# A change to a kernel

A Trainium2 kernel in raw Bass. Each change is traced through the code before it is run; then its result is given, and at the end why.

## The inputs

From the reference program:

~~~python
D_MODEL = 1024
BATCH = 1
SEQ = 2048
DEPTH = 2
DEC_BATCH = 8
DEC_SEQ = 4
PAST_LEN = 2048
PAGE_SIZE = 128
A_HEADS = 8
A_KV_HEADS = 2
A_GROUP = A_HEADS // A_KV_HEADS
A_HEAD_DIM = 64
WINDOW = 128
A_ROT_DIM = A_HEAD_DIM // 4
ROPE_THETA_A = 500000.0
B_HEADS = 4
B_DK = 128
B_DV = 128
RET_CHUNK = 128
ROPE_THETA_B = 10000.0
EPS = 1e-6
A_WIDTH = A_HEADS * A_HEAD_DIM
A_KV_WIDTH = A_KV_HEADS * A_HEAD_DIM
B_QK_WIDTH = B_HEADS * B_DK
B_V_WIDTH = B_HEADS * B_DV
MIX_WIDTH = A_WIDTH + B_V_WIDTH
SPLITS = (A_WIDTH, A_KV_WIDTH, A_KV_WIDTH, A_WIDTH, B_QK_WIDTH, B_QK_WIDTH, B_V_WIDTH, B_V_WIDTH)
IN_WIDTH = A_WIDTH + 2 * A_KV_WIDTH + A_WIDTH + 2 * B_QK_WIDTH + 2 * B_V_WIDTH
kernel_name = 'hymba_swa_sink_retention_step'
_drawn_inputs = setup_inputs
def setup_inputs(seed: int = 0) -> dict:
    key = jax.random.key(seed)
    ks = jax.random.split(key, 11)
    w_buf = min(WINDOW, PAST_LEN)
    f32 = jnp.float32
    return {
        'x_prompt': jax.random.normal(ks[0], (BATCH, SEQ, D_MODEL), f32),
        'x_sample': jax.random.normal(ks[1], (DEC_BATCH, DEC_SEQ, D_MODEL), f32),
        'cache_swa_k': jax.random.normal(ks[2], (DEPTH, DEC_BATCH, w_buf, A_KV_HEADS, A_HEAD_DIM), f32),
        'cache_swa_v': jax.random.normal(ks[3], (DEPTH, DEC_BATCH, w_buf, A_KV_HEADS, A_HEAD_DIM), f32),
        'state_ret': 0.5 * jax.random.normal(ks[4], (DEPTH, DEC_BATCH, B_HEADS, B_DK, B_DV), f32),
        'w_in': jax.random.normal(ks[5], (DEPTH, D_MODEL, IN_WIDTH), f32) * (D_MODEL ** -0.5),
        'w_out': jax.random.normal(ks[6], (DEPTH, MIX_WIDTH, D_MODEL), f32) * (MIX_WIDTH ** -0.5),
        'norm_g': 1.0 + 0.02 * jax.random.normal(ks[7], (DEPTH, D_MODEL), f32),
        'q_norm_g': 1.0 + 0.02 * jax.random.normal(ks[8], (DEPTH, A_HEAD_DIM), f32),
        'k_norm_g': 1.0 + 0.02 * jax.random.normal(ks[9], (DEPTH, A_HEAD_DIM), f32),
        'sinks': 0.5 * jax.random.normal(ks[10], (DEPTH, A_HEADS), f32),
    }
def setup_inputs(seed=0):
    import zlib
    import numpy as np
    out = dict(_drawn_inputs(seed))
    spreads = {}
    factors = {'q_norm_g': 8.0, 'sinks': 47.389}
    for name, (base, spread) in spreads.items():
        noise = np.random.default_rng([zlib.crc32(name.encode()), seed]).standard_normal(out[name].shape)
        drawn = base * np.exp(spread * noise) if base else spread * noise
        out[name] = jnp.asarray(drawn.astype(out[name].dtype))
    for name, factor in factors.items():
        out[name] = (out[name] * factor).astype(out[name].dtype)
    return out
~~~

## The kernel

This version passes the check below. Parts that the changes do not touch are left out, as marked.

~~~python
import concourse.bass as bass
from concourse import mybir
from contextlib import ExitStack
F32 = mybir.dt.float32
F16 = mybir.dt.float16
BF16 = mybir.dt.bfloat16
I32 = mybir.dt.int32
U16 = mybir.dt.uint16
ALU = mybir.AluOpType
ACT = mybir.ActivationFunctionType
AX = mybir.AxisListType
D_MODEL, SEQ, DEPTH, DEC_BATCH, DEC_SEQ, PAST = 1024, 2048, 2, 8, 4, 2048
# ... lines 13 to 18 left out
KT = D_MODEL // P
TILES = SEQ // P
STEPS = TILES + 1
NS = DEC_BATCH * DEC_SEQ
ROWS = SEQ + NS
A_W, KV_W, B_W = A_HEADS * A_DIM, A_KV * A_DIM, B_HEADS * DK
IN_W = 2 * A_W + 2 * KV_W + 4 * B_W
MIX_W = A_W + B_W
N_A = 2 * A_W + 2 * KV_W
N_B = 4 * 2 * DK
N_O = D_MODEL
SHIFT = 512
H_SCALE = 2.0 ** 10
TOP = 2.0 ** -14
TINY = 1e-30
NEG = -3e38
QK_TOP = 2.0 ** 11
P_TOP = 2.0 ** 14
V_DOWN = 2.0 ** -19
GAIN_MIN = 2.0 ** -40
# ... lines 39 to 44 stand in the diff
PIECES = 9 * TILES + 4
APIECE0 = {"A": 0, "B0": 3 * STEPS, "B1": 4 * STEPS}
APIECES = 5 * STEPS
MIX_OUT = (26, 25)
MIX_OUT0 = {"A": (0, 0), "B0": (9, 8), "B1": (17, 17)}
KEYS = DEC_BATCH * WINDOW
def lam(h):
    return 1.0 - 2.0 ** (-5.0 - h)
def bfloat16_bits(x):
    import numpy as np
    return (np.ascontiguousarray(x, dtype=np.float32).view(np.uint32) >> 16).astype(np.uint16)
def constants():
    import numpy as np
    f = np.float32
    c = {}
    pos = np.arange(SEQ)
    ps = PAST + np.arange(NS) % DEC_SEQ
    for name, theta, half in (("a", 500000.0, ROT // 2), ("b", 10000.0, DK // 2)):
# ... lines 63 to 98 left out
    cols[:NS, 24:32] = bs[:, None] == np.arange(DEC_BATCH)[None, :]
    c["decay"], c["decay_s"], c["cols"] = dec.astype(f), decs.astype(f), cols.astype(f)
    c["ident"] = np.eye(P, dtype=f)
    return c
class Step:
    def __init__(self, c, i=0, at=0):
        self.v, self.half, self.par = c + 2 * i, c // 2 + i, c % 2
        self.fixed = isinstance(i, int)
        self.sample = self.fixed and c == at
        self.first = self.fixed and c == (1 if at == 0 else 0)
        self.rows = NS if self.sample else P
        self.tile = self.v - 1 if not self.fixed or c > at else c
        self.col = SEQ if self.sample else self.tile * P
        self.c, self.i, self.at = c, i, at
    def __add__(self, d):
        return Step(self.c + d, self.i, self.at)
    def __sub__(self, d):
        return Step(self.c - d, self.i, self.at)
# ... lines 117 to 122 stand in the diff
    def __init__(self, eng, sem, links, times):
        self.eng, self.sem, self.links, self.base, self.n = eng, sem, links, times * links, 0
    def __call__(self, ins):
        self.n += 1
        ins.then_inc(self.sem, 1)
        self.eng.wait_ge(self.sem, self.base + self.n)
    def end(self, unwaited=0):
        assert self.n + unwaited == self.links, (self.n, self.links)
def early(c, i=0):
    s = Step(c, 2 * i)
    s.ring, s.turn = c % 4, c // 4 + i
    return s
def trunk(nc, x_prompt, x_sample, cache_k, cache_v, state_ret, w_in, w_out, norm_g, q_g, k_g, sinks,
          rope_ap, rope_as, rope_bp, rope_bs, mask_a, mask_s, decay, decay_s, cols, ident,
          y_p, y_s, nk_p, nv_p, nst_p, nk_s, nv_s, nst_s, mixed):
    with ExitStack() as ctx:
        def sb(name, shape, dt=F32):
            return ctx.enter_context(nc.sbuf_tensor(name, shape, dt))
        def sem(name):
            return ctx.enter_context(nc.semaphore(name))
        hT = sb("hT", [P, 2, KT, ROWS], F16)
        w_a = sb("w_a", [P, SHIFT + KT * N_A])
        w_b = sb("w_b", [P, SHIFT + KT * N_B])
# ... lines 146 to 154 left out
        g_all = sb("g_all", [P, DEPTH, KT])
# ... lines 156 to 161 left out
        ones = sb("ones", [P, KT])
        g_cur = sb("g_cur", [P, KT])
        w_mx, w_m1, w_am, w_q, w_s, w_gs = (sb(n, [P, m]) for n, m in (
            ("w_mx", KT), ("w_m1", 1), ("w_am", 1), ("w_q", 1), ("w_s", 1), ("w_gs", KT)))
        cs = {k: sb(f"cs_{k}", [P, 8]) for k in ("A", "B0", "B1", "O")}
# ... lines 167 to 170 left out
        xss, xms, xy, xt = (sb(n, [P, m]) for n, m in (("xss", 2), ("xms", 2), ("xy", 4), ("xt", 2)))
# ... lines 172 to 199 left out
        mT = tuple(r2[:, o:o + 1024].bitcast(F16).rearrange("p (e n) -> p e n", e=2 * KT) for o in (2336, 1312))
        mTs = r2[:, 0:256].bitcast(F16).rearrange("p (e n) -> p e n", e=2 * KT)
        mh = tuple(r2[:, o:o + 1024].bitcast(F16).rearrange("p (e n) -> p e n", e=2) for o in (3360, 288))
# ... lines 203 to 211 left out
        pe_piece, act_piece, dve_piece = sem("pe_piece"), sem("act_piece"), sem("dve_piece")
# ... lines 213 to 231 left out
        o_tm = (sem("mixedT_landed0"), sem("mixedT_landed1"))
        x_hi, x_lo = sem("x_hi"), sem("x_lo")
        h_sq, h_rs, h_xn, h_t, h_hi, h_lo = (sem(n) for n in (
            "h_squares", "h_rstd", "h_normed", "h_transposed", "h_hi", "h_lo"))
# ... lines 236 to 239 left out
        ch_ou, ch_p, ch_h = sem("chain_o_unscale"), sem("chain_prologue"), sem("chain_h")
# ... lines 241 to 243 left out
        SLOT = {"A": w_a, "B0": w_b, "B1": w_a, "O": w_b}
        WIDTH = {"A": N_A, "B0": N_B, "B1": N_B, "O": N_O}
        CH = {"A": CH_A, "B0": CH_2, "B1": CH_2, "O": CH_2}
        def hb(ph):
            return int(ph[1])
        def an(L, s):
            return L * STEPS + s.v
        def bn(ph, L, s):
            return (L * 2 + hb(ph)) * STEPS + s.v
        def hn(L, s):
            return (L + 1) * STEPS + s.v
        def tn(L, s):
            return L * TILES + s.v - 1
        def pro(L):
            return isinstance(L, int) and L < 0
        def h_banks(s):
            return XX if s.par else (TK, S0)
        def mT_of(s):
            if s.sample:
# ... lines 263 to 269 stand in the diff
            return xn if s.par else xn2
        def wn(L, kind):
            return L * 4 + BLOCKS.index(kind)
        def lpar(ph, s):
            return (s.par + 1) % 2 if ph == "B0" else s.par
        def mix_count(ph, L, s):
            p = lpar(ph, s)
            return L * MIX_OUT[p] + MIX_OUT0[ph][p] + s.half + 1
        def piece(ph, L, s, p):
            if s.sample:
                return L * PIECES + PIECE0[ph] + 2 * s.at
            n = 3 if ph == "A" else 2
            if s.fixed and s.c < s.at:
                return L * PIECES + PIECE0[ph] + s.c * n + p
            return L * PIECES + PIECE0[ph] + 1 - n + s.v * n + p
        def bank(ph, s, p):
            if s.sample:
                return PP[PIECE0[ph] % 2]
            if ph == "A":
                return PP[(s.par + p) % 2]
            return PP[(PIECE0[ph] + p + (0 if s.fixed and s.c < s.at else 1)) % 2]
        def quarter(ph, j):
            return PP[PIECE0[ph] % 2][j * NS:(j + 1) * NS, :]
# ... lines 293 to 300 left out
        def raw(kind, k, c=None):
            c0, n = (0, WIDTH[kind]) if c is None else CH[kind][c]
            return SLOT[kind][:, run(SHIFT + k * WIDTH[kind] + c0, n)]
        W_CHUNKS = {b: KT * len(CH[b]) for b in BLOCKS}
        def wparts(L, kind, k=KT, c=0):
            before = sum(W_CHUNKS[b] for b in BLOCKS[:BLOCKS.index(kind)])
            return L * sum(W_CHUNKS.values()) + before + k * len(CH[kind]) + c
        def hcols(s):
            return slice(s.col, s.col + s.rows) if s.fixed else bass.ds(s.col, P)
# ... lines 310 to 314 left out
        def load_weights(eng, kind, layer):
# ... lines 316 to 320 left out
            for k in range(KT):
# ... lines 322 to 337 left out
        def _(pe):
            def proj(ph, L, s, p, k0, k1):
# ... lines 340 to 342 left out
                if k0 == 0:
                    pe.wait_ge(dve_piece, j)
                    if ph == "O" and p == 0:
                        pe.wait_ge(o_tm[s.par], mt_count(L, s) + 16)
                    if ph == "A" and p == 0:
                        pe.wait_ge(h_lo, 16 * (L * STEPS + s.v + 1))
                for k in range(k0, k1):
                    for part, wpart in ((0, 0), (0, 1), (1, 0)):
                        if ph == "O":
                            lhs = mT_of(s)[:, part * KT + k, 0:s.rows]
                        else:
                            lhs = hT[:, part, k, hcols(s)]
                        last = nc.tensor.matmul(
                            out[0:s.rows, 0:n], lhs, w16(ph, k, p, wpart),
                            start=(k == 0 and part == 0 and wpart == 0),
                            stop=(k == KT - 1 and part == 1))
                if k1 == KT:
                    last.then_inc(pe_piece, 1)
            def proj_sample(ph, L):
                s = Step(0) if ph == "A" else mid(SAMPLE_AT)
                j0 = piece(ph, L, s, 0)
                pe.wait_ge(dve_piece, j0 + 1 if ph == "A" else j0)
                if ph == "O":
                    pe.wait_ge(o_tm[s.par], mt_count(L, s) + 16)
                if ph == "A":
                    pe.wait_ge(h_lo, 16 * (L * STEPS + SAMPLE_AT + 1))
                for k in range(KT):
                    for part, wpart in ((0, 0), (0, 1), (1, 0)):
                        lhs = mTs[:, part * KT + k, :] if ph == "O" else hT[:, part, k, SEQ:SEQ + NS]
# ... lines 372 to 375 left out
                        for j, w in enumerate(cols):
                            last = nc.tensor.matmul(
                                quarter(ph, j)[:, 0:CH_A[j][1] if ph == "A" else 256], lhs, w,
                                start=(k == 0 and part == 0 and wpart == 0),
                                stop=(k == KT - 1 and part == 1))
# ... lines 381 to 410 left out
            def a_S(L, s, g):
# ... lines 412 to 426 left out
                else:
                    for i in range(2):
                        h = 2 * g + i
                        for q, kT in ((0, kT_hi), (0, kT_lo), (1, kT_hi)):
                            for kv in range(A_KV):
                                d = slice(kv * A_DIM, (kv + 1) * A_DIM)
                                last = nc.tensor.matmul(SS[kv][:, i * 256:(i + 1) * 256],
                                                        qT16[d, q, h * P:(h + 1) * P],
                                                        kT[d, :, :].rearrange("p b t -> p (b t)"),
                                                        start=(q == 0 and kT is kT_hi), stop=(q == 1))
# ... lines 437 to 478 left out
            def b_ST(ph, L, s):
                r = s.rows
                if s.fixed and s.c == s.at + 1:
# ... lines 482 to 520 left out
            def tr8(src, banks, r):
                for k in range(KT):
# ... lines 523 to 525 left out
            def h_T(s):
                if not (s.fixed and s.c < 2):
# ... lines 528 to 530 left out
            def step2(ph, L, s, f):
                for p in range(2):
                    for half in range(2):
                        proj(ph, L, s, p, half * KT // 2, (half + 1) * KT // 2)
                        for work in f[2 * p + half]:
                            work()
            def a_step(L, s, f):
                q = KT // 4
                proj("A", L, s, 0, 0, 3 * q)
                f[0]()
                proj("A", L, s, 0, 3 * q, KT)
                proj("A", L, s, 1, 0, KT // 2)
                f[1]()
                proj("A", L, s, 1, KT // 2, KT)
# ... lines 545 to 547 left out
                proj("A", L, s, 2, 3 * q, KT)
# ... lines 549 to 580 left out
            with pe.Fori(0, (STEPS - 3) // 2) as i:
# ... lines 582 to 584 left out
            def layer(L, last):
                E, F = Step(STEPS - 1), mid(STEPS - 1)
                T0, T1, S, T2 = (mid(c) for c in range(4))
# ... lines 588 to 593 left out
                with pe.Fori(0, (STEPS - 3) // 2) as i:
# ... lines 595 to 607 left out
                for ph in ("B0", "B1"):
# ... lines 609 to 614 left out
                    step2(ph, L, T2, [
                        [lambda: b_ST(ph, L, T1)],
                        [lambda: b_OS(ph, L, T1), lambda: b_T(ph, L, S)],
                        [lambda: b_ST(ph, L, S)],
                        [lambda: b_OS(ph, L, S)]])
                    step2(ph, L, mid(4), b_work(ph, L, mid(4)))
                    with pe.Fori(0, (STEPS - 5) // 2 - hb(ph)) as i:
                        for c in (5, 6):
                            step2(ph, L, mid(c, i), b_work(ph, L, mid(c, i)))
# ... lines 624 to 630 left out
                pe.wait_ge(w_lo, wparts(L, "O"))
                step2("O", L, T0, [[lambda: b_ST("B1", L, F)], [lambda: b_OS("B1", L, F)], [], []])
                step2("O", L, T1, none)
                proj_sample("O", L)
                with pe.Fori(0, (STEPS - 3) // 2) as i:
                    for c in (3, 4):
                        step2("O", L, mid(c, i), none)
            with pe.Fori(0, DEPTH - 1) as L:
                layer(L, False)
            layer(DEPTH - 1, True)
        @block.vector
        def _(v):
            V = nc.vector
            def rsqrt(ch, x, y, t):
                ch(V.tensor_scalar(y.bitcast(I32), x.bitcast(I32), 1, None, ALU.logical_shift_right))
                V.tensor_scalar(x, x, -0.5, None, ALU.mult)
                ch(V.tensor_scalar(y.bitcast(I32), y.bitcast(I32), -1.0, MAGIC, ALU.mult, ALU.add))
                for _ in range(NEWTON):
# ... lines 649 to 656 stand in the diff
                if k == KT - 1:
                    last.then_inc(ch_wm, 1)
            def w_top(L, kind):
                n = 2 * wn(L, kind)
                v.wait_ge(ch_wm, n + 1)
                V.tensor_tensor(w_mx[:, :], w_mx[:, :], ones[:, :] if kind == "O" else g_cur[:, :],
                                ALU.mult).then_inc(ch_wm, 1)
                v.wait_ge(ch_wm, n + 2)
                V.tensor_reduce(w_m1[:, :], w_mx[:, :], AX.X, ALU.max,
                                apply_absolute_value=True).then_inc(w_max, 1)
            def w_low(L, kind, k, c):
                v.wait_ge(w_hi, wparts(L, kind, k, c) + 1)
                V.scalar_tensor_tensor(out=w16(kind, k, c, 1), in0=raw(kind, k, c), scalar=w_gs[:, run(k, 1)],
                                       in1=w16(kind, k, c, 0), op0=ALU.mult, op1=ALU.subtract).then_inc(w_lo, 1)
            def w_scale(L, kind):
                ch = Chain(v, ch_ws, 4, wn(L, kind))
                v.wait_ge(w_all, wn(L, kind) + 1)
                ch(V.tensor_scalar(w_q[:, :], w_am[:, :], TOP, TINY, ALU.mult, ALU.max))
# ... lines 675 to 693 left out
            def a_land_q(L, s):
# ... lines 695 to 700 left out
                g = qk_g[0:r, 0, :].unsqueeze(1).broadcast_to([r, A_HEADS, A_DIM])
                last = V.scalar_tensor_tensor(out=q, in0=src, scalar=cs["A"][0:r, 0:1], in1=g, op0=ALU.mult,
                                              op1=ALU.mult)
                if not s.sample:
                    last.then_inc(dve_piece, 1)
                V.tensor_reduce(ss[0:r, 0:8], sq[0:r, 0:A_W].rearrange("p (h d) -> p h d", d=A_DIM),
                                AX.X, ALU.add)
            def a_land_k(L, s):
                r, b = s.rows, s.par
                ch = Chain(v, ch_an, 4 + RSQRT_LINKS, an(L, s))
# ... lines 711 to 714 left out
                g = qk_g[0:r, 1, :].unsqueeze(1).broadcast_to([r, A_KV, A_DIM])
                last = V.scalar_tensor_tensor(out=k, in0=src, scalar=cs["A"][0:r, 0:1], in1=g, op0=ALU.mult,
                                              op1=ALU.mult)
                if not s.sample:
                    last.then_inc(dve_piece, 1)
                ch(V.tensor_reduce(ss[0:r, 8:10], sq[0:r, A_W:A_W + KV_W].rearrange("p (h d) -> p h d", d=A_DIM),
                                   AX.X, ALU.add))
                ch(V.tensor_scalar(ss[0:r, :], ss[0:r, :], 1.0 / A_DIM, EPS, ALU.mult, ALU.add))
                y = rs[0:r, b, :]
                rsqrt(ch, ss[0:r, :], y, rt[0:r, :])
                return ch
            def a_rotate(L, s, ch):
                r, b, y = s.rows, s.par, rs[0:s.rows, s.par, :]
                x = land[0:r, b, 0:A_W + KV_W].rearrange("p (h d) -> p h d", d=A_DIM)
                ch(V.tensor_tensor(x, x, y.unsqueeze(2).broadcast_to([r, A_HEADS + A_KV, A_DIM]), ALU.mult))
                tab = t_ras[0:r, :, :] if s.sample else (
                    t_rap[:, s.tile, :, :] if s.fixed else
# ... lines 732 to 735 left out
                cos = tab[:, 0, :].unsqueeze(1).broadcast_to([r, n, half])
                sin = tab[:, 1, :].unsqueeze(1).broadcast_to([r, n, half])
# ... lines 738 to 742 left out
                V.tensor_tensor(xb, rp1[0:r, :, 1, :], rp2[0:r, :, 0, :], ALU.add).then_inc(a_qk, 1)
# ... lines 744 to 750 left out
            def gate(ph, L, s, p, n, col):
                r, b = s.rows, lpar(ph, s)
                v.wait_ge(act_piece, apiece(ph, L, s, 2) + 1)
                th = land[0:r, b, col:col + n]
# ... lines 755 to 758 left out
                V.scalar_tensor_tensor(out=th, in0=th, scalar=1.0, in1=src,
                                       op0=ALU.add, op1=ALU.mult).then_inc(dve_piece, 1)
            def a_vcopy(L, s):
# ... lines 762 to 764 left out
                ch = Chain(v, ch_v, 1, tn(L, s))
# ... lines 766 to 779 left out
            def a_softmax(L, s, g):
                n = 2 * an(L, s) + g
                ch = Chain(v, ch_asm, 3, 2 * L + g) if s.sample else Chain(v, ch_asp, 2, 2 * tn(L, s) + g)
                alone(v, a_s, n + 1)
                if s.sample:
                    parts = ((S0[:, :], 0, 512), (S1[:, :], 512, 512), (TK[:, 0:NS], KEYS, NS))
                    for q, (src, o, w) in enumerate(parts):
                        last = V.tensor_tensor_reduce(
                            out=prob[:, o:o + w], in0=src, in1=t_ms[:, o:o + w].bitcast(BF16), scale=1.0,
                            scalar=-3e38,
                            op0=ALU.add, op1=ALU.max, accum_out=mr[:, g, q:q + 1])
# ... lines 791 to 794 left out
                    V.tensor_tensor(sd[:, g, 0:1], nm[:, g, 0:1], sks[:, g:g + 1], ALU.add).then_inc(a_sm, 1)
                else:
                    m = t_ma[:, 2 if s.first else s.par, :].bitcast(BF16)
                    for h in range(A_GROUP):
                        last = V.tensor_tensor_reduce(
                            out=prob[:, h * 256:(h + 1) * 256], in0=SS[h // 2][:, (h % 2) * 256:(h % 2) * 256 + 256],
                            in1=m, scale=1.0, scalar=-3e38, op0=ALU.add, op1=ALU.max,
# ... lines 802 to 806 left out
                    V.tensor_tensor(sd[:, g, :], nm[:, g, :], sk[:, gs], ALU.add).then_inc(a_sm, 1)
                ch.end()
            def a_mix(L, s, g):
                n, b = 2 * an(L, s) + g, s.par
                ch = Chain(v, ch_amx, 3, n)
                w = 1 if s.sample else A_GROUP
                v.wait_ge(a_ex, n + 1)
                ch(V.tensor_tensor(rr[:, g, 0:w], rsum[:, g, 0:w], es[:, g, 0:w], ALU.add))
# ... lines 815 to 841 left out
            def b_rope(ph, L, s):
                r, b = s.rows, lpar(ph, s)
                v.wait_ge(pe_piece, piece(ph, L, s, 0) + 1)
                tab = t_rbs[0:r, :, :] if s.sample else (
                    t_rbp[:, s.tile, :, :] if s.fixed else
                    t_rbp[:, bass.ds(s.tile, 1), :, :].rearrange("p o c d -> p (o c) d"))
                if s.sample:
                    for j in range(2):
                        src = quarter(ph, j)[:, 0:256].rearrange("p (g d) -> p g d", d=DK // 2)
                        for out, i in ((t1, 0), (t2, 1)):
                            last = V.scalar_tensor_tensor(
                                out=out[0:r, j * 256:(j + 1) * 256].rearrange("p (g d) -> p g d", d=DK // 2), in0=src,
                                scalar=cs[ph][0:r, 0:1],
                                in1=tab[:, i, :].unsqueeze(1).broadcast_to([r, 4, DK // 2]),
# ... lines 856 to 858 left out
                else:
                    src = bank(ph, s, 0)[0:r, :].rearrange("p (g d) -> p g d", d=DK // 2)
                    for out, i in ((t1, 0), (t2, 1)):
                        last = V.scalar_tensor_tensor(
                            out=out[0:r, :].rearrange("p (g d) -> p g d", d=DK // 2), in0=src,
                            scalar=cs[ph][0:r, 0:1], in1=tab[:, i, :].unsqueeze(1).broadcast_to([r, 8, DK // 2]),
                            op0=ALU.mult, op1=ALU.mult)
                    last.then_inc(dve_piece, 1)
                    v.wait_ge(dve_piece, piece(ph, L, s, 0) + 2)
# ... lines 868 to 870 left out
                V.tensor_tensor(o[:, :, 1, :], a[:, :, 1, :], c[:, :, 0, :], ALU.add).then_inc(b_qk, 1)
# ... lines 872 to 881 left out
            def b_vbd(ph, L, s):
                v.wait_ge(act_piece, apiece(ph, L, s, 1) + 1)
                b = lpar(ph, s)
                for h in range(2):
                    x = vd[0:NS, b, h * P:(h + 1) * P].unsqueeze(1).broadcast_to([NS, DEC_BATCH, P])
                    m = t_cols[0:NS, 24:32].unsqueeze(2).broadcast_to([NS, DEC_BATCH, P])
                    last = V.tensor_tensor(vbd[0:NS, h, :, :], x, m, ALU.mult)
                last.then_inc(b_vb, 1)
            def b_state(ph, L, s):
                v.wait_ge(b_o, bn(ph, L, s) + 1)
                st, h0 = state, 2 * hb(ph)
                if s.sample:
                    for h in range(2):
                        for q, bk in enumerate(((S1, X0), (X1, S0))[h]):
                            x = stS[:, h, 4 * q:4 * q + 4, :]
                            last = V.scalar_tensor_tensor(out=x, in0=x, scalar=lam(h0 + h) ** DEC_SEQ,
                                                          in1=bk[:, :].rearrange("p (b v) -> p b v", v=DV),
                                                          op0=ALU.mult, op1=ALU.add)
# ... lines 900 to 903 left out
                else:
                    for h in range(2):
                        x = st[:, h * P:(h + 1) * P]
                        last = V.scalar_tensor_tensor(out=x, in0=x, scalar=lam(h0 + h) ** P,
                                                      in1=S1[:, h * P:(h + 1) * P], op0=ALU.mult, op1=ALU.add)
                    last.then_inc(b_su, 1)
            def b_mix(ph, L, s):
                r, n, b = s.rows, bn(ph, L, s), lpar(ph, s)
                ch = Chain(v, ch_bo, 4 + RSQRT_LINKS, n)
# ... lines 913 to 915 left out
                ch(V.tensor_scalar(oms[0:r, :], oms[0:r, :], EPS, None, ALU.add))
                rsqrt(ch, oms[0:r, :], oy[0:r, :], ot[0:r, :])
# ... lines 918 to 927 left out
            def o_scale(L, s):
                r, b = s.rows, s.par
                ch = Chain(v, ch_om, 2, L * STEPS + s.v)
# ... lines 931 to 935 left out
            def o_unscale(L, s):
                r, b = s.rows, s.par
                ch = Chain(v, ch_ou, 1, L * STEPS + s.v)
# ... lines 939 to 954 left out
                    last = V.tensor_tensor(hT[:, 1, 4 * q:4 * q + 4, hcols(s)], src,
                                           hT[:, 0, 4 * q:4 * q + 4, hcols(s)], ALU.subtract)
                last.then_inc(h_lo, 16)
            def o_add(L, s, p):
                r, b = s.rows, s.par
                v.wait_ge(pe_piece, piece("O", L, s, p) + 1)
                if p == 0:
                    v.wait_ge(x_ld[b], 16 * (L * (9 - b) + s.half + 1))
                if s.sample:
                    for j in range(2 * p, 2 * p + 2):
                        x = xt_[0:r, b, j * 256:(j + 1) * 256]
                        last = V.scalar_tensor_tensor(out=x, in0=quarter("O", j)[:, 0:256], scalar=mdd[0:r, b:b + 1],
                                                      in1=x, op0=ALU.mult, op1=ALU.add)
                    if p == 1:
                        last.then_inc(dve_piece, 1)
                    return
                x = xt_[0:r, b, p * 512:(p + 1) * 512]
                V.scalar_tensor_tensor(out=x, in0=bank("O", s, p)[0:r, :], scalar=mdd[0:r, b:b + 1], in1=x,
# ... lines 973 to 983 stand in the diff
                r, cols = (NS, slice(0, 1)) if j == 0 else (P, slice(0, 2))
                ch = Chain(v, ch_p, 1 + RSQRT_LINKS, j)
                v.wait_ge(h_sq, 2 * j + 1)
                ch(V.tensor_scalar(xms[0:r, cols], xss[0:r, cols], 1.0 / D_MODEL, EPS, ALU.mult, ALU.add))
                y = xy[0:r, 2 * (j % 2) + cols.start:2 * (j % 2) + cols.stop]
                rsqrt(ch, xms[0:r, cols], y, xt[0:r, cols])
                V.tensor_scalar(y, y, H_SCALE, None, ALU.mult).then_inc(h_rs, 1 if j == 0 else 2)
                ch.end()
            E = Step(STEPS - 1)
            v.sem_inc(dve_piece, 1)
            V.memset(ones[:, :], 1.0)
            V.memset(r2[:, :], 0.0).then_inc(init, 1)
            v.wait_ge(init, 1)
            v.wait_ge(id_ld, ID_LOADS * 16)
            V.memset(kT_hi[:, :, :], 0.0)
            V.memset(kT_lo[:, :, :], 0.0)
            w_gain(0).then_inc(ch_l, 1)
            v.wait_ge(ch_l, 1)
# ... lines 1002 to 1004 left out
            for j in range(1, PAIRS + 1):
# ... lines 1006 to 1016 left out
                if j > 3:
                    for q in PRO_K[j - 4]:
                        for c in range(3):
                            w_low(0, "A", q, c)
            h_lo_part(E)
            v.wait_ge(c_ld, CONST_LOADS * 16)
            def layer(L, last):
# ... lines 1024 to 1032 left out
                ch = Chain(v, ch_g, 6, L)
# ... lines 1034 to 1041 left out
                def a_step(s, k=None):
                    if not (s.fixed and s.c < 2):
                        a_lo(L, s - 1)
                    a_land_q(L, s)
                    if not (s.fixed and s.c < 2):
# ... lines 1047 to 1049 left out
                    if not (s.fixed and s.c < 2):
# ... lines 1051 to 1053 left out
                    if k is not None:
                        w_low(L, "B0", k, 0)
# ... lines 1056 to 1064 left out
                    if k is not None:
                        w_low(L, "B0", k, 1)
                for c in range(CV0):
# ... lines 1068 to 1075 left out
                with v.Fori(0, KT // 2) as i:
                    for c in (0, 1):
                        a_step(Step(CV0 + c, i), c + 2 * i)
                for c in range(CV0 + KT, STEPS):
                    a_step(Step(c))
                T0, T1, S, T2 = (mid(c) for c in range(4))
                F = mid(STEPS - 1)
# ... lines 1083 to 1100 left out
                def b_step(ph, s, k=None):
# ... lines 1102 to 1104 left out
                    if k is not None:
                        w_low(L, nxt, k, 0)
# ... lines 1107 to 1109 left out
                    if k is not None:
                        w_low(L, nxt, k, 1)
                for ph, nxt in (("B0", "B1"), ("B1", "O")):
# ... lines 1113 to 1119 left out
                    b_rope(ph, L, S)
                    gate(ph, L, S, 1, 256, 768)
                    b_decay(ph, L, T1)
                    b_vbd(ph, L, S)
                    b_state(ph, L, T1)
                    b_mix(ph, L, T1)
                    b_decay(ph, L, S)
# ... lines 1127 to 1130 left out
                    b_state(ph, L, S)
                    b_mix(ph, L, S)
                    for c in range(4, CV0):
                        b_step(ph, mid(c))
# ... lines 1135 to 1141 left out
                    with v.Fori(0, KT // 2) as i:
                        for c in (0, 1):
                            b_step(ph, mid(CV0 + c, i), c + 2 * i)
# ... lines 1145 to 1155 left out
                gate("B1", L, F, 1, 256, 768)
                o_scale(L, S)
                b_decay("B1", L, F)
                o_mlo(L, T1)
                b_state("B1", L, F)
                b_mix("B1", L, F)
                o_add(L, T0, 0)
                o_mlo(L, S)
                def o_step(s, k=None):
                    far = not (s.fixed and s.c >= STEPS - 2)
                    if not (s - 1).sample:
                        o_add(L, s - 1, 1)
                    if not (s.fixed and s.c == 1):
                        old = T0 if s.sample else T1 if s.fixed and s.c == SAMPLE_AT + 1 else s - 2
                        v.wait_ge(dve_piece, piece("O", L, old, 1) + 2)
                        o_unscale(L, s)
                    if far:
                        o_scale(L, s + 2)
# ... lines 1174 to 1208 stand in the diff
                    h_rstd(L, F)
                    x_low(L, F)
            with v.Fori(0, DEPTH - 1) as L:
                layer(L, False)
            layer(DEPTH - 1, True)
        @block.scalar
        def _(act):
            A = nc.scalar
            def w_high(L, kind, k, c):
                act.wait_ge(w_sc, wn(L, kind) + 1)
                done = wparts(L, kind, k, c)
                if not isinstance(done, int) or done > 0:
                    act.wait_ge(w_lo, done)
                A.activation(w16(kind, k, c, 0), raw(kind, k, c), ACT.Copy,
                             scale=w_gs[:, run(k, 1)]).then_inc(w_hi, 1)
            def a_q(L, s):
                r = s.rows
                act.wait_ge(pe_piece, piece("A", L, s, 0) + 1)
# ... lines 1227 to 1230 left out
            def a_kv(L, s):
# ... lines 1232 to 1235 left out
                if s.fixed and s.c == 2:
# ... lines 1237 to 1292 left out
            def b_vg(ph, L, s):
                r, b, c = s.rows, lpar(ph, s), cs[ph]
                act.wait_ge(pe_piece, piece(ph, L, s, 1) + 1)
                if ph == "B0" and s.fixed and s.c == 1:
# ... lines 1297 to 1313 left out
            def b_tout(ph, L, s):
                act.wait_ge(b_tk, bn(ph, L, s) + 1)
                if s.sample:
                    A.activation(qkT[:, 0:4 * NS], TK[:, 0:4 * NS], ACT.Copy)
                    for h in range(2):
                        last = A.activation(
                            qtm[:, h, :].rearrange("p (b x) -> p b x", x=NS + DEC_SEQ)[:, :, 0:DEC_SEQ],
                            TK[:, h * NS:(h + 1) * NS].rearrange("p (b x) -> p b x", x=DEC_SEQ), ACT.Copy)
                else:
                    last = A.activation(qkT[:, :], TK[:, :], ACT.Copy)
                last.then_inc(b_te, 1)
            def b_squares(ph, L, s):
                r = s.rows
                act.wait_ge(b_o, bn(ph, L, s) + 1)
                for h in range(2):
                    last = A.activation(osq[0:r, h * P:(h + 1) * P], OB[0:r, h * P:(h + 1) * P], ACT.Square,
                                        accum_out=oss[0:r, h:h + 1])
                last.then_inc(b_sq, 1)
# ... lines 1332 to 1339 stand in the diff
            def h_squares(L, s):
                r = s.rows
                if pro(L):
                    act.wait_ge(x4_ld[s.ring], 16 * (s.turn + 1))
                    x, out, col = x4[0:r, s.ring, :], xsq, 0 if s.par or s.sample else 1
                    if not s.sample:
                        act.wait_ge(h_sq, s.v)
                else:
                    act.wait_ge(dve_piece, piece("O", L, s, 1) + 2)
                    x, out, col = xt_[0:r, s.par, :], xjunk, 0
                A.activation(out[0:r, :], x, ACT.Square, accum_out=xss[0:r, col:col + 1]).then_inc(h_sq, 1)
            def h_norm(s):
                r, x, col = s.rows, x4[0:s.rows, s.ring, :], 0 if s.sample else (2, 3, 0, 1)[(s.c - 1) % 4]
                if not (s.fixed and s.c < 2):
                    act.wait_ge(h_t, s.v - 1)
                act.wait_ge(h_rs, s.v + 1)
                A.activation(xn_of(s)[0:r, :], x, ACT.Copy, scale=xy[0:r, col:col + 1]).then_inc(h_xn, 1)
            def h_hi_part(s):
# ... lines 1358 to 1385 left out
            def layer(L, last):
                def a_step(s, k=None):
                    tail, old = not s.sample, not (s.fixed and s.c < 2)
# ... lines 1389 to 1398 left out
                    if k is not None:
# ... lines 1400 to 1407 left out
                    if k is not None:
# ... lines 1409 to 1412 left out
                for c in range(CV0):
                    a_step(Step(c))
                with act.Fori(0, KT // 2) as i:
                    for c in (0, 1):
                        a_step(Step(CV0 + c, i), c + 2 * i)
                for c in range(CV0 + KT, STEPS):
# ... lines 1419 to 1423 left out
                T0, T1, S, T2 = (mid(c) for c in range(4))
                F = mid(STEPS - 1)
# ... lines 1426 to 1431 left out
                def b_step(ph, s, k=None):
                    nxt = "B1" if ph == "B0" else "O"
                    b_tout(ph, L, s - 1)
                    if k is not None:
# ... lines 1436 to 1438 left out
                    if k is not None:
                        w_high(L, nxt, k, 1)
                for ph in ("B0", "B1"):
# ... lines 1442 to 1447 left out
                    b_vg(ph, L, S)
                    b_tout(ph, L, T1)
                    b_squares(ph, L, T1)
                    b_tout(ph, L, S)
                    act.wait_ge(b_mx, bn(ph, L, T1) + 1)
                    b_vg(ph, L, T2)
                    b_squares(ph, L, S)
                    for c in range(4, CV0):
                        b_step(ph, mid(c))
                    with act.Fori(0, KT // 2) as i:
                        for c in (0, 1):
                            b_step(ph, mid(CV0 + c, i), c + 2 * i)
                    b_step(ph, F - 1)
                    if ph == "B0":
                        b_step(ph, F)
                o_mhi(L, T0)
                b_tout("B1", L, F - 1)
                b_squares("B1", L, F - 1)
                b_vg("B1", L, F)
# ... lines 1467 to 1475 stand in the diff
                    if not (s.fixed and s.c >= STEPS - 2):
                        o_mhi(L, s + 2)
                    if k is not None:
                        w_high(L + 1, "A", k, 0)
                    if not last:
                        x_high(L, s - 1)
# ... lines 1482 to 1493 stand in the diff
                    x_high(L, F)
            with act.Fori(0, DEPTH - 1) as L:
                layer(L, False)
            layer(DEPTH - 1, True)
        @block.gpsimd
        def _(pool):
            G = nc.gpsimd
            def share_max(L, kind):
                alone(pool, w_max, wn(L, kind) + 1)
                G.partition_all_reduce(w_am[:, :], w_m1[:, :], P, bass.bass_isa.ReduceOp.max).then_inc(w_all, 1)
            load_weights(G, "A", 0)
            for p in range(2):
                pool.sem_inc(mix_out[p], 16)
            pool.sem_inc(st_out, 64)
            share_max(0, "A")
# ... lines 1509 to 1515 stand in the diff
                layer(L, False)
            layer(DEPTH - 1, True)
        @block.sync
        def _(sp):
            def xs(s, prompt, sample):
                return sample if s.sample else (
                    prompt[s.col:s.col + P, :] if s.fixed else prompt[bass.ds(s.col, P), :])
            def load_x(L, s, prompt, sample):
                sp.dma_start(xt_[0:s.rows, s.par, :], xs(s, prompt, sample)).then_inc(x_ld[s.par], 16)
            def mixed_rows(s):
                return slice(s.col, s.col + s.rows) if s.fixed else bass.ds(s.col, P)
            def store_mix(ph, L, s):
                p = lpar(ph, s)
                if ph == "A":
                    sp.wait_ge(a_mx, 2 * an(L, s) + 2)
                    c0, n = 0, A_W
                else:
                    sp.wait_ge(b_mx, bn(ph, L, s) + 1)
                    c0, n = A_W + hb(ph) * 256, 256
                sp.dma_start(mixed[mixed_rows(s), c0:c0 + n], mix[0:s.rows, p, 0:n]).then_inc(mix_out[p], 16)
            def load_mixed(L, s):
                p = s.par
                if s.fixed and s.c <= SAMPLE_AT:
                    for c in (1, 2):
                        sp.wait_ge(mix_out[c % 2], 16 * mix_count("B1", L, mid(c)) + 16)
# ... lines 1541 to 1552 left out
            def load_gains(layer):
                one = slice(layer, layer + 1) if isinstance(layer, int) else bass.ds(layer, 1)
                for c, src in enumerate((q_g, k_g)):
                    sp.dma_start(qk_g[:, c, :], src[one, :].broadcast_to([P, A_DIM])).then_inc(qk_ld, 16)
# ... lines 1557 to 1570 left out
            for l in range(DEPTH):
                loads.append((sk_all[:, l, :], sinks[l:l + 1, :].broadcast_to([P, A_HEADS])))
                for h in range(A_HEADS):
                    g, q = h // A_GROUP, h % A_GROUP
                    loads.append((sks_all[q * NS:(q + 1) * NS, l, g:g + 1],
                                  sinks[l:l + 1, h:h + 1].broadcast_to([NS, 1])))
# ... lines 1577 to 1596 left out
            def layer(L, last):
# ... lines 1598 to 1608 left out
                with sp.Fori(0, (STEPS - 3) // 2) as i:
# ... lines 1610 to 1616 left out
                T0, T1, S, T2 = (mid(c) for c in range(4))
                F = mid(STEPS - 1)
                def mixed_T(s):
                    if s.fixed and s.c == 1:
                        alone(sp, b_o, bn("B1", L, F) + 1)
                    elif not s.sample and not (s.fixed and s.c == 0):
                        old = T0 if s.fixed and s.c == SAMPLE_AT + 1 else T1 if s.fixed and s.c == SAMPLE_AT + 2 else s - 2
                        alone(sp, pe_piece, piece("O", L, old, 1) + 1)
                    alone(sp, o_lo, L * STEPS + s.v + 1)
                    sp.dma_start_transpose(mT_of(s), mh_of(s)[0:s.rows, :, :].rearrange("p e n -> p (e n)")
                                           ).then_inc(o_tm[s.par], 16)
# ... lines 1628 to 1631 left out
                for ph in ("B0", "B1"):
                    store_mix(ph, L, T0)
                    store_mix(ph, L, T1)
                    for h in range(2):
                        sp.wait_ge(b_su, bn(ph, L, S) + 1)
                        dst = at(nst_s)[:, :, 2 * hb(ph) + h, :, :].rearrange("o b k v -> k (o b) v")
                        sp.dma_start(dst, stS[:, h, :, :]).then_inc(sts_out, 16)
                    store_mix(ph, L, S)
# ... lines 1640 to 1647 left out
                    with sp.Fori(0, (STEPS - 5) // 2) as i:
                        for c in (3, 4):
                            store_mix(ph, L, mid(c, i))
                    if ph == "B1":
                        mixed_T(T0)
                        load_mixed(L, S)
# ... lines 1654 to 1664 left out
                def store_y(s):
                    sp.wait_ge(dve_piece, piece("O", L, s, 1) + 2)
# ... lines 1667 to 1669 left out
                def o_step(s):
                    if not s.sample and not (s.fixed and s.c == STEPS - 1):
                        mixed_T(s + 1)
                    if not (s.fixed and s.c >= STEPS - 3):
                        sp.wait_ge(o_lo, L * STEPS + (s + 1).v + 1)
                        load_mixed(L, s + 3)
                    if s.fixed and s.c == STEPS - 2 and not last:
                        load_caches(L + 1)
                    p = s - 1
                    store_y(p)
                    if not (s.fixed and s.c == STEPS - 1):
                        alone(sp, y_out[p.par], 16 * (L * (9 - p.par) + p.half + 1))
                        load_x(L, s + 1, ys, ysm)
                    if s.fixed and s.c == 1:
                        mixed_T(T2)
                for c in range(1, 4):
                    o_step(mid(c))
                with sp.Fori(0, (STEPS - 9) // 2) as i:
                    for c in (4, 5):
                        o_step(mid(c, i))
                for c in range(STEPS - 5, STEPS):
                    o_step(mid(c))
# ... lines 1692 to 1694 left out
            with sp.Fori(0, DEPTH - 1) as L:
# ... lines 1696 to 1714 left out
def kernel(**inputs):
# ... lines 1716 to 1722 left out
    for name in _INS + _CONSTS:
        a = _np.ascontiguousarray(inputs[name] if name in _INS else tables[name])
        arrays[f"in_{name}"] = a
        args.append(nc.dram_tensor(f"in_{name}", a.shape, _mybir.dt.from_np(a.dtype), kind="ExternalInput").ap())
    for i, shape in enumerate(_OUTS):
        args.append(nc.dram_tensor(f"out_{i}", shape, _mybir.dt.float32, kind="ExternalOutput").ap())
# ... lines 1729 to 1732 left out
~~~

## The check

Each version is built for the chip and then run in the instruction-level simulator with its race detector on. The run must end, and the outputs must be finite and agree with the reference within bounds. A version can fail by a data race, a semaphore race, a deadlock, NaN or inf, wrong values, a read of memory that it has not written, or a refusal by the build. The simulator fills memory that was never written with NaN and refuses most reads of bytes that still belong to an earlier tile. The race detector takes semaphore waits and drains, with what follows from them, as order. Queue order serves between TensorE's matmuls and transposes, except in the row-tile case below; on another engine it does not order a compute instruction's write after an earlier compute instruction's read, whatever the distance. It also counts as data races, when nothing orders them, two engines on one PSUM bank and 32-partition quadrant, reads included; two matmuls from different row tiles of one tiling mode into one bank and quadrant; and two Pool instructions in which different Q7 cores both read or both write the same 16 partitions, the cores being counted from each operand's start partition. A wait on an engine's compute instruction covers its earlier compute instructions. Most reads of SBUF or PSUM bytes last written under another tensor's name are refused, padding included.

## Change 1, to the kernel above

~~~diff
--- before.py
+++ after.py
@@ -39,6 +39,7 @@
 MAGIC = 1597463007.0
 NEWTON = 3
 RSQRT_LINKS = 2 + 3 * NEWTON
+RSQRT1_LINKS = 2 + 2 * NEWTON
 CH_A = ((0, A_W), (A_W, 2 * KV_W), (A_W + 2 * KV_W, A_W))
 CH_2 = ((0, 512), (512, 512))
 PIECE0 = {"A": 0, "B0": 3 * TILES + 1, "B1": 5 * TILES + 2, "O": 7 * TILES + 3}
@@ -117,6 +118,7 @@
 SAMPLE_AT = 2
 PRO_K = ((0, 1), (2, 3), (4, 5), (6,), (7,))
 CV0 = 7
+CVO = 8
 def mid(c, i=0):
     return Step(c, i, SAMPLE_AT)
 class Chain:
@@ -263,7 +265,7 @@
                 return mTs
             return mT[s.par if s.fixed and s.c < SAMPLE_AT else 1 - s.par]
         def mh_of(s):
-            return mh[0 if s.fixed and s.c < SAMPLE_AT else 1 - s.par]
+            return mh[0 if s.fixed and s.c < SAMPLE_AT else s.par]
         def mt_count(L, s):
             return 16 * (L * (9 - s.par) + s.half)
         def xn_of(s):
@@ -649,8 +651,13 @@
                     ch(V.tensor_tensor(t, y, y, ALU.mult))
                     ch(V.tensor_tensor(t, t, x, ALU.mult))
                     ch(V.scalar_tensor_tensor(out=y, in0=t, scalar=1.5, in1=y, op0=ALU.add, op1=ALU.mult))
-            def bc(col, n):
-                return col.broadcast_to([col.shape[0], n])
+            def rsqrt1(ch, x, y, t):
+                ch(V.tensor_scalar(y.bitcast(I32), x.bitcast(I32), 1, None, ALU.logical_shift_right))
+                V.tensor_scalar(x, x, -0.5, None, ALU.mult)
+                ch(V.tensor_scalar(y.bitcast(I32), y.bitcast(I32), -1.0, MAGIC, ALU.mult, ALU.add))
+                for _ in range(NEWTON):
+                    ch(V.tensor_scalar(t, y, y, x, ALU.mult, ALU.mult))
+                    ch(V.tensor_scalar(y, t, 1.5, y, ALU.add, ALU.mult))
             def w_absmax(L, kind, k):
                 v.wait_ge(w_ld[k // 4], 64 * (wn(L, kind) + 3 + 2 * L))
                 last = V.tensor_reduce(w_mx[:, k:k + 1], raw(kind, k), AX.X, ALU.max, apply_absolute_value=True)
@@ -973,11 +980,11 @@
                                        op0=ALU.mult, op1=ALU.add).then_inc(dve_piece, 1)
             def h_rstd(L, s):
                 r, b = s.rows, s.par
-                ch = Chain(v, ch_h, 1 + RSQRT_LINKS, L * STEPS + s.v)
+                ch = Chain(v, ch_h, 1 + RSQRT1_LINKS, L * STEPS + s.v)
                 v.wait_ge(h_sq, hn(L, s) + 1)
                 ch(V.tensor_scalar(xms[0:r, 0:1], xss[0:r, 0:1], 1.0 / D_MODEL, EPS, ALU.mult, ALU.add))
                 y = xy[0:r, b:b + 1]
-                rsqrt(ch, xms[0:r, 0:1], y, xt[0:r, 0:1])
+                rsqrt1(ch, xms[0:r, 0:1], y, xt[0:r, 0:1])
                 V.tensor_scalar(y, y, H_SCALE, None, ALU.mult).then_inc(h_rs, 1)
                 ch.end()
             def h_rstd_pair(j):
@@ -1174,35 +1181,37 @@
                     if s.sample:
                         o_add(L, s, 0)
                         o_add(L, s, 1)
+                    if not last:
+                        h_rstd(L, s - 1)
                     if k is not None:
                         w_low(L + 1, "A", k, 0)
-                    if not last:
-                        h_rstd(L, s - 1)
                     if far:
                         o_mlo(L, s + 2)
                     if not last:
                         x_low(L, s - 1)
+                    if k is not None:
+                        w_low(L + 1, "A", k, 1)
                     if not s.sample:
                         o_add(L, s, 0)
                     if k is not None:
-                        w_low(L + 1, "A", k, 1)
                         w_low(L + 1, "A", k, 2)
                 if not last:
                     w_gain(L + 1).then_inc(ch_l, 1)
                     v.wait_ge(ch_l, L * 2 + 3)
-                for c in range(1, CV0):
+                for c in range(1, CVO):
                     o_step(mid(c))
-                    if not last and 3 <= c < 6:
-                        for q in ((0, 1), (2, 3, 4), (5, 6, 7))[c - 3]:
+                    if not last and 4 <= c < 7:
+                        for q in ((0, 1), (2, 3, 4), (5, 6, 7))[c - 4]:
                             w_absmax(L + 1, "A", q)
-                    if not last and c == 5:
+                    if not last and c == 6:
                         w_top(L + 1, "A")
-                    if not last and c == 6:
+                    if not last and c == 7:
                         w_scale(L + 1, "A")
-                with v.Fori(0, KT // 2) as i:
+                with v.Fori(0, KT // 2 - 1) as i:
                     for c in (0, 1):
-                        o_step(mid(CV0 + c, i), None if last else c + 2 * i)
-                o_step(F - 1)
+                        o_step(mid(CVO + c, i), None if last else c + 2 * i)
+                for k in (KT - 2, KT - 1):
+                    o_step(mid(CVO + k), None if last else k)
                 o_step(F)
                 o_add(L, F, 1)
                 if not last:
@@ -1332,8 +1341,8 @@
             def o_mhi(L, s):
                 r, b = s.rows, s.par
                 act.wait_ge(o_sc, L * STEPS + s.v + 1)
-                if s.fixed and s.c == 1:
-                    act.wait_ge(o_tm[0], mt_count(L, s - 1) + 16)
+                if s.fixed and s.c in (1, SAMPLE_AT):
+                    act.wait_ge(o_tm[1 - b], mt_count(L, s - 1) + 16)
                 elif not (s.fixed and s.c == 0):
                     act.wait_ge(o_tm[b], mt_count(L, s))
                 A.activation(mh_of(s)[0:r, 0, :], mxt[0:r, b, :], ACT.Copy, scale=minv[0:r, b:b + 1]).then_inc(o_hi, 1)
@@ -1467,9 +1476,9 @@
                 o_mhi(L, T1)
                 b_tout("B1", L, F)
                 b_squares("B1", L, F)
+                o_mhi(L, S)
                 act.wait_ge(st_out, (L + 1) * 64 + 64)
                 act.wait_ge(b_sq, bn("B1", L, F) + 1)
-                o_mhi(L, S)
                 def o_step(s, k=None):
                     if not last:
                         h_squares(L, s - 1)
@@ -1482,12 +1491,13 @@
                     if k is not None:
                         w_high(L + 1, "A", k, 1)
                         w_high(L + 1, "A", k, 2)
-                for c in range(1, CV0):
+                for c in range(1, CVO):
                     o_step(mid(c))
-                with act.Fori(0, KT // 2) as i:
+                with act.Fori(0, KT // 2 - 1) as i:
                     for c in (0, 1):
-                        o_step(mid(CV0 + c, i), None if last else c + 2 * i)
-                o_step(F - 1)
+                        o_step(mid(CVO + c, i), None if last else c + 2 * i)
+                for k in (KT - 2, KT - 1):
+                    o_step(mid(CVO + k), None if last else k)
                 o_step(F)
                 if not last:
                     h_squares(L, F)
@@ -1509,7 +1519,7 @@
             def layer(L, last):
                 for kind, after in (("B0", "A"), ("B1", "B0"), ("O", "B1"), ("A", "O"))[:3 if last else 4]:
                     nl = L + 1 if kind == "A" else L
-                    pool.wait_ge(dve_piece, L * PIECES + PIECE0[after] + 1)
+                    pool.wait_ge(dve_piece, L * PIECES + PIECE0[after] + (3 if kind == 'A' else 1))
                     load_weights(G, kind, nl)
                     share_max(nl, kind)
             with pool.Fori(0, DEPTH - 1) as L:
~~~

### Trace

1. Hunks in order.
- Constants: `RSQRT1_LINKS = 8` and `CVO = 8`.
- `mh_of`: for c >= 2 the slot of `mh` goes from `1 - s.par` to `s.par`. The slots are r2 columns 3360:4384 (mh[0]) and 288:1312 (mh[1]).
- `bc` removed, `rsqrt1` added (VectorE, [P,1] operands).
- `h_rstd`: `ch_h` links and `rsqrt1`; buffers `xms`, `xy`, `xt`.
- Vector `o_step`: `h_rstd` before `w_low(k,0)`, and `w_low(k,1)` before `o_add(s,0)`. The absmax/top/scale work moves one step later, and the loops start at 8.
- `o_mhi`: c = 2 waits on `o_tm[1]`.
- Scalar: `o_mhi(L, S)` moves ahead of the `st_out` and `b_sq` waits; the loops follow CVO.
- Pool: loading of the next A weights waits for +3 instead of +1 on `dve_piece`.

2. `rsqrt1`. Links are shift, magic and three rounds of two, so 2 + 6 = 8. With the first mean, `h_rstd` uses 9 = `1 + RSQRT1_LINKS`, so `ch.end()` holds. The base is (L*17 + v)*9. The calls come in the order v = 0..15 from `h_rstd(L, s - 1)` and then F, so `ch_h` grows by 9 per call with no gap. The unchained `x *= -0.5` follows a waited shift, and the next chained instruction's wait covers it before `t = y*y*x`.

3. Are the operands legal? `V.tensor_scalar(t, y, y, x, ...)` has two [P,1] pointer scalars. The Trainium skill's VectorE page requires two such scalars to share a dtype; both are fp32. Every operand starts at partition 0, so that page's quadrant hang does not arise. In `V.tensor_scalar(y, t, 1.5, y, ...)` the output equals the second scalar on a single element, which needs the old value before it can produce the new one. The arithmetic is (y*y)*x and then (t+1.5)*y, as before. Closed.

4. Is `bc` still called? No printed line calls it; left-out lines cannot be searched.

5. Loop coverage. Vector and scalar run c = 1..7, then three trips giving 8,9 / 10,11 / 12,13 with k = 0..5. Fixed 14 (k=6), 15 (k=7) and F = 16 follow. At c = 14 `far` is true and s+2 is 16; at 15 it is false. Nothing is skipped or repeated. `w_low` with integer k already appears in `h_rstd_pair`'s surrounding loop as `w_low(0, "A", q, c)`.

6. Weight timing. PIECE0["O"] = 115. Once piece j is consumed, `dve_piece` stands at j+2 because of the initial `v.sem_inc(dve_piece, 1)`. The old bound 116 meant B1 finished. The new 118 means pieces 115 and 116 of T0 are consumed, which `o_add(T0, 1)` completes in `o_step(1)`. The absmax begins after step 4, `w_top` runs after 6, `w_scale` after 7, and k=0 starts at 8. Pool needs only VectorE's step 1 and `w_max`, so no cycle appears. All eight raw blocks have been reduced before the first `w_high` overwrites them, through `w_sc`.

7. Cross waits per k. ScalarE: h_squares, o_mhi(s+2), w_high(k,0), x_high, w_high(k,1), w_high(k,2). VectorE: h_rstd, w_low(k,0), o_mlo(s+2), x_low, w_low(k,1), o_add, w_low(k,2). `w_high(k,1)` waits for w_low(k,0), earlier in the VectorE order. `w_high(k,2)` waits for w_low(k,1), which needs only w_high(k,1). x_high(s-1) comes after h_rstd(s-1). The waits can all be met. The next step's w_high(k,0) waits for w_low(k-1,2), at the end of the previous step.

8. New `mh` slots: c=0→0, 1→0, 2→0, 3→1, 4→0, 5→1, ..., 15→1, 16→0. For c=1 the wait is `o_tm[0]` >= 16*9L+16, T0's transpose. For c=2 it is `o_tm[1]` >= 16*8L+16, T1's transpose, which read mh[0]. That DMA followed `o_lo` of T1, so VectorE's write is covered too. For c=4 `mt_count` is 16*(9L+2): T0 and S are done. For c=5 it is 16*(8L+2), so T2 (mh[1]) is done. From then on the slot alternates with parity, matching `o_tm[b]`.

9. Can the `o_tm[1]` wait be met by other increments? The second odd transpose is T2's. It needs `o_lo` of T2, hence `o_mhi(T2)`, which itself waits for T1's 16. The two never overlap.

10. Deadlock through the moved `o_mhi(L, S)`? It needs T1's transpose, which needs `o_lo(T1)` and `b_o` of F. `b_tout` F and `b_squares` F precede it on ScalarE, while `o_mlo(T1)` precedes `b_state` F on VectorE. VectorE reaches `o_mlo(S)` only after `b_mix` F, whose input from `b_squares` is already issued. The place of `mixed_T(T1)` is left out, but nothing printed makes it depend on S.

11. What did the passed-over waits protect? mh[1] at 288:1312 is now first written by c=3 in `o_step(1)`, after both waits. S goes into mh[0], already in use by T0 and T1. But `o_lo(S)` also gates `mixed_T(S)`, a DMA into `mTs` at r2 0:256. `b_sq` still reaches it, since VectorE runs `o_mlo(S)` after `b_mix` F. `st_out` no longer does through ScalarE. Does `state` share r2 0:256? Its placement, and the SP lines around the state store, are left out. The DMA page of the Trainium skill does not order a later DMA behind an earlier one on one queue, so an alias there would be a race unless SP waits itself. No printed line shows such an alias.

12. End of layer. F now reads mh[0] and step 15 reads mh[1]. `load_caches(L + 1)` is issued at c = 15 just after `mixed_T(F)`; its destination and waits are left out. Next-layer work after PE's A piece is safe, because PE's F projection waits for `o_tm[0]` first.

13. Weighing. Counts, loops, slots and waits agree wherever they are printed. The riskiest new access is `o_mhi(L, S)` writing mh[0]; `act.wait_ge(o_tm[1 - b], mt_count(L, s - 1) + 16)` closes it. What remains is a possible race through unseen r2 aliases: `mTs` against the state store, or the cache load against mh[0]. The forecast is a pass, with a data race as the main alternative.

Verdict before the run: it passes the check (chance of passing: 68 in 100).

### Result

The version passed the check. It also gave the right result on a Trainium2 chip.

## Why change 1 passed

A near version deadlocked:

~~~text
DeadlockException: Deadlock detected!
simulate(): machine quiescent with 6 timeline(s) still parked — deadlock:
  Core 0: DVE waits for SP, SP waits for DVE.
  The program has branches, so an instruction said to be still to come may never run.
  Core 0: DVE is stuck at I-10467 (TensorReduce, kernel.py:939): mixed_loaded1 (Sem154) is 128 and must be >= 144. SP I-16706 (DMACopy, kernel.py:1550) adds 16 on each pass of its loop, and SP is stuck in that loop at I-17006; 9 more instructions would add to it.
[cut]
~~~

From that version to this one:

~~~diff
--- before.py
+++ after.py
@@ -1208,7 +1208,9 @@
                     if not last and c == 7:
                         w_scale(L + 1, "A")
-                with v.Fori(0, KT // 2) as i:
+                with v.Fori(0, KT // 2 - 1) as i:
                     for c in (0, 1):
                         o_step(mid(CVO + c, i), None if last else c + 2 * i)
+                for k in (KT - 2, KT - 1):
+                    o_step(mid(CVO + k), None if last else k)
                 o_step(F)
                 o_add(L, F, 1)
@@ -1492,7 +1494,9 @@
                 for c in range(1, CVO):
                     o_step(mid(c))
-                with act.Fori(0, KT // 2) as i:
+                with act.Fori(0, KT // 2 - 1) as i:
                     for c in (0, 1):
                         o_step(mid(CVO + c, i), None if last else c + 2 * i)
+                for k in (KT - 2, KT - 1):
+                    o_step(mid(CVO + k), None if last else k)
                 o_step(F)
                 if not last:
~~~

The delicate place is the tail of the O steps. In `o_step`, `far = not (s.fixed and s.c >= STEPS - 2)` with STEPS = 17 can stop `o_scale(L, s + 2)` only when the step is fixed. In this version the loop covers 8 to 13, and `o_step(mid(CVO + k), ...)` issues 14 and 15 as fixed steps. At 14 `far` is true and step 16 is scaled; at 15 it is false.

The near version looped `KT // 2` times, so 15 was the loop step 9 + 2*3, which is not fixed. `far` stayed true and step 17 was scaled, which does not exist. SP guards `load_mixed(L, s + 3)` with `STEPS - 3` on fixed steps, so it loads only through 16. The odd steps 1 to 15 are eight loads, or 128; the message's 144 is a ninth, which only SP's next layer pass would issue. Likely the stuck TensorReduce is in `o_scale`, whose body is left out, and SP waits for VectorE's remaining `x_lo` counts.

ScalarE's matching guard on `o_mhi(L, s + 2)` needs the same peeling.

The deciding rule comes from the code: a bound tested on `s.fixed` never holds for a step built from a `Fori`'s run-time index.

The trace in hindsight. Step 5 decided it: "at 15 it is false" is exactly the guard that the near version lost. It did not say that the guard works only because 15 is issued as a fixed step, and step 13 named the `mh` slot write as the riskiest access instead. 

Steps 4, 10, 11 and 12 rested on left-out lines: calls of `bc`, the place of `mixed_T(T1)`, aliases in `r2`, and the destination of `load_caches`. The pass settles the doubts about the `st_out` move and the cache load as far as the simulator's race detector goes. For the chip, one correct run shows only that the result came out right.

To carry over. When a software pipeline's loop start moves, recount which trailing iterations stay inside the dynamic loop, because look-ahead guards that test for a fixed step do nothing there.
